# A change to a kernel

A Trainium2 kernel in raw Bass. Each change is traced through the code before it is run; then its result is given, and at the end why.

## The inputs

From the reference program:

~~~python
D_MODEL = 1024
BATCH = 1
SEQ = 512
DEPTH = 1
HEAD_DIM = 64
A_HEADS = 6
A_BRANCHES = ((128, 1), (512, 4), (2048, 16))
B_HEADS = 4
B_KEY_DIM = 32
B_VAL_DIM = 64
B_GATE_RANK = 16
B_GATE_TAU = 16.0
B_CHUNK = 16
C_HEADS = 6
C_BLOCK = 256
C_TOPK = 3
C_QCHUNK = 16
REL_BUCKETS = 32
REL_MAX_DIST = 2048
D_FF = 4 * D_MODEL
EPS = 1e-6
NEG_INF = -1e30
A_WIDTH = A_HEADS * HEAD_DIM
B_QK = B_HEADS * B_KEY_DIM
B_WIDTH = B_HEADS * B_VAL_DIM
C_WIDTH = C_HEADS * HEAD_DIM
MIX_WIDTH = A_WIDTH + B_WIDTH + C_WIDTH
IN_SIZES = (A_WIDTH, A_WIDTH, A_WIDTH, B_QK, B_QK, B_WIDTH, B_WIDTH, B_GATE_RANK, C_WIDTH, C_WIDTH, C_WIDTH)
IN_WIDTH = sum(IN_SIZES)
DEPTH_2 = 2
GRID_W = 64
CTX_LEN = 256
MLA_HEADS = 8
QK_NOPE = 64
QK_ROPE = 32
V_HEAD = 64
Q_LORA = 384
KV_LORA = 256
AXIS_ROPE = QK_ROPE // 2
ROPE_BASE = 10000.0
Q_BLOCK = 128
FNET_GROUPS = 4
FNET_GROUP_W = 64
FNET_W = FNET_GROUPS * FNET_GROUP_W
HYENA_W = 256
HYENA_CONV = 3
FILTER_EMB = 33
FILTER_ORDER = 64
OFF_Q = 0
def setup_inputs(seed=0):
    out = dict(first_inputs(seed))
    for name, value in second_inputs(seed + 1).items():
        if name != "x":
            out[name + "_2"] = value
    return out
def setup_inputs(seed=0):
    import zlib
    import numpy as np
    out = dict(_drawn_inputs(seed))
    spreads = {}
    factors = {'norm1_w': 3.53,
     'gla_b_a': 3.81,
     'gla_norm_w': 8.0,
     'norm2_w': 3.112,
     'final_norm_w': 2.7,
     'ctx_2': 4.752,
     'norm1_g_2': 3.416,
     'q_norm_g_2': 8.0,
     'kv_norm_g_2': 8.0,
     'hy_conv_b_2': 8.0,
     'hy_b1_2': 7.602,
     'hy_freq_2': 8.0,
     'hy_b2_2': 5.654,
     'norm2_g_2': 4.334}
    for name, (base, spread) in spreads.items():
        noise = np.random.default_rng([zlib.crc32(name.encode()), seed]).standard_normal(out[name].shape)
        drawn = base * np.exp(spread * noise) if base else spread * noise
        out[name] = __import__('jax').numpy.asarray(drawn.astype(out[name].dtype))
    for name, factor in factors.items():
        out[name] = (out[name] * factor).astype(out[name].dtype)
    return out
~~~

## The kernel

This version passes the check below. Parts that the changes do not touch are left out, as marked.

~~~python
import math
from contextlib import ExitStack
import numpy as np
import concourse.bass as bass
from concourse import mybir
F32 = mybir.dt.float32
F32R = mybir.dt.float32r
ALU = mybir.AluOpType
ACT = mybir.ActivationFunctionType
AX = mybir.AxisListType
P = 128
D = 1024
KT = D // P
S = 512
SC = 256
T2 = S + SC
DH = 64
EPS = 1e-6
A_HEADS = 6
B_HEADS, B_DK, B_DV, B_RANK, B_CHUNK, B_TAU = 4, 32, 64, 16, 16, 16.0
C_HEADS = 6
NCHUNK = S // B_CHUNK
# ... lines 23 to 26 left out
NOPE, ROPE = 64, 32
# ... lines 28 to 36 left out
STRIP = 640
def rel_bucket(n):
    n = np.maximum(n, 0)
    exact = REL_BUCKETS // 2
    logv = (np.log(np.maximum(n, 1).astype(np.float32) / exact) / np.float32(math.log(REL_MAX / exact)))
    large = np.minimum(exact + (logv * (REL_BUCKETS - exact)).astype(np.int32), REL_BUCKETS - 1)
    return np.where(n < exact, n, large)
def shape_constants():
    f64 = np.float64
    c = {}
    c["ident"] = np.eye(P)
    c["row"] = np.tile(np.arange(11) == 5, (P, 1)).astype(f64)
# ... lines 49 to 55 stand in the diff
    c["bucket_of"][:REL_BUCKETS] = np.arange(REL_BUCKETS)[:, None] == rel_bucket(dist)[None, :]
    times = (dist <= 128) * 1.0 + (dist % 4 == 0) + (dist % 16 == 0)
    log_a = np.where((dist >= 0) & (times > 0), np.log(np.maximum(times, 1)), NEG)
    c["log_reach"] = np.zeros((P, STRIP))
    c["log_reach"][:A_HEADS] = log_a
    c["log_reach"][A_HEADS:A_HEADS + C_HEADS] = np.where(dist >= 0, 0.0, NEG)
    inv = (np.float32(10000.0) ** (-np.arange(0, 16, 2, dtype=np.float32) / 16)).astype(np.float32)
    tok = np.arange(S)
    ang = np.concatenate([(tok // 64).astype(np.float32)[:, None] * inv, (tok % 64).astype(np.float32)[:, None] * inv], 1)
    j = np.arange(ROPE)
    which = j // 16 * 8 + j % 8
    c["rope"] = np.tile(np.cos(ang)[:, which].T, (P // ROPE, 1))
    c["rope_sin"] = np.tile(np.sin(ang)[:, which].T, (P // ROPE, 1))
    first_half = np.where(np.arange(P) % 16 < 8, 1.0, -1.0)
    c["sign"] = np.stack([-first_half, first_half], 1)
    g = np.arange(P)
    same = g[:, None] // 64 == g[None, :] // 64
# ... lines 73 to 80 stand in the diff
    return np.ascontiguousarray(table.reshape(k // P, P, m).transpose(1, 0, 2).reshape(P, -1))
def sequence_tables():
    out = {}
    for L, name in ((S, "x"), (SC, "c")):
        t = np.arange(L)
# ... lines 86 to 102 left out
        ang = (np.float32(2.0 * math.pi) * t.astype(np.float32)[:, None] / np.float32(L) * fr).astype(np.float32)
# ... lines 104 to 143 left out
    def did(self, name, key):
        name, part = PART_OF.get(name, (name, None))
        key = key if part is None else (part, key)
        assert (name, key) not in self.at, (name, key)
        self.counts[name] = self.counts.get(name, 0) + 1
        self.at[name, key] = self.counts[name]
        return self.sem(name), 1
    def when(self, name, key):
        name, part = PART_OF.get(name, (name, None))
        key = key if part is None else (part, key)
        return self.sem(name), (self.known[name, key] if self.known else 1)
# ... lines 155 to 157 left out
    def did(self):
        self.total += 16
        return self.sem, 16
def build(nc, dr, out_t, plan, known):
    with ExitStack() as top:
        led = Ledger(nc, top, known)
        did, when = led.did, led.when
# ... lines 165 to 177 left out
        C = {n: keep("c_" + n, [P, CONST_W[n]]) for n in CONSTS if n not in ("bucket_of", "log_reach", "rope_sin")}
# ... lines 179 to 188 left out
        def place(name, shape, offset, dtype=F32):
            assert arena + offset + 4 * int(np.prod(shape[1:])) <= nc.sbuf_usable_end, name
            return nc.alloc_sbuf_tensor_at(name, shape, dtype, offset=arena + offset)
        HS_1 = place("normed_1", [P, 2, KT, S], 0, F32R)
        V = place("values", [P, S // P, D], 32768)
# ... lines 194 to 196 left out
        bucket_of = place("c_bucket_of", [P, STRIP], 70656)
        log_reach = place("c_log_reach", [P, STRIP], 73216)
# ... lines 199 to 201 left out
                 [again(f"att_prob_odd_{i}", [(i + 1) * P], kept, at)
                  for i, (kept, at) in enumerate((("s_fw1", 0), ("c_dft64", 0), ("s_fw3", 4 * S), ("c_rope", 0)))]]
        ST = [place("strips_0", [P, S], 86016), place("strips_1", [P, S], 88064), again("strips_2", [S], "s_fw3"), B_[:, 4, :]]
        cond_in = place("cond_in", [P, 3, 2 * KT], 86016)
        att_st = place("att_stat", [P, 8, 4], 110784)
# ... lines 207 to 214 stand in the diff
        gla["state"] = beside("state", [NCHUNK, DH], 0)
        mix_6, mix_7 = tile("mix_6", 7), tile("mix_7", 8)
        HS_T1 = place("mix_split_1", [P, 2, KT, S], 0, F32R)
        G1 = place("hidden_1", [P, 2, 2 * GROUP, S], 32768, F32R)
        act_tmp_1 = place("hidden_tmp_1", [P, 2, S], 65536)
# ... lines 220 to 238 left out
        VH = place("v_heads", [P, 2, MH * 2 * DH], 73760, F32R)
# ... lines 240 to 259 left out
        psum = top.enter_context(nc.psum_tensor("psum", [P, 8, 512], F32))
# ... lines 261 to 268 left out
        def bank(b, w=512, n=1):
            if n == 1:
                return psum[:, b, 0:w]
            return psum[:, b:b + 2, :].rearrange("p b w -> p (b w)")[:, 0:w]
# ... lines 273 to 279 left out
        bank_of = {}
# ... lines 281 to 314 left out
        MOD_LATE = [(t, half) for half in range(2) for t in range(48)]
# ... lines 316 to 326 left out
        def in1_kept(i, b):
            dst, src = in1_home(i), psum[:, b, :]
            if i not in [q for q, _ in PAIRS]:
                return dst, src
            dst, src = (x.rearrange("p (b c) -> p b c", c=P) for x in (dst, src))
            return dst[:, :, ::-1], src
# ... lines 333 to 338 left out
            return IN1[BEFORE + u] if BEFORE + u < len(IN1) else None
        GATE, VT, PAIR, KTOK, U_AT, CARRY, GATES, ROOTS = 4, 14, 18, 50, 53, 81, (105, 113), 102
        SPLIT_MIX = {113: 0, 114: 1, 115: 2, 116: 5, 117: 6, 118: 3, 119: 4}
        OUT_ORDER, OUT_CUTS = [0, 1, 2, 5, 6, 3, 4, 7], (2, 4, 6, 7)
        def gap_step(h):
            s = (h - PAIR + 3) // 2
            return s if (h - PAIR) % 2 and 0 <= s < B_CHUNK else None
        def u_step(h):
            g, r = divmod(h - U_AT, 6)
            return 4 * g + r if 0 <= g < 4 and r < 4 else None
# ... lines 349 to 354 stand in the diff
            pr, r = divmod(h - CARRY - 7 - n, 8)
            return pr if r == 0 and 0 <= pr < 2 else None
        def prob_columns(u, i):
            x = att_pt[u % 2]
            if i == 0:
                return x[:, 0:P].unsqueeze(1)[:, :, ::-1]
# ... lines 361 to 453 left out
        def tensor_program(pe):
# ... lines 455 to 528 left out
            def product_as_made(tag, tiles, x, ranges, x_ready, evac, bs, at, order=range(KT), places=None, ends=True):
                for k in range(KT + 1):
                    if k < KT:
                        pe.wait_ge(*when(*x_ready(k)[0]))
                    for parts, kk in ((((0, 0), (1, 0)), k), (((0, 1),), k - 1)):
# ... lines 534 to 537 left out
                        for (i, _), b, load in zip(tiles, bs, at):
# ... lines 539 to 543 left out
                            for part_w, part_x in parts:
                                for r, (lo, hi) in enumerate(ranges):
                                    to, c = (r, 0) if places is None else places[r]
# ... lines 547 to 645 left out
            def project_values(half, banks):
                for t in range(4):
                    bank_of["v1", half, t] = banks[t]
                for s in range(4):
                    j = split_at[use_load("w_v1", (half, s), split=True)]
                    pe.wait_ge(*when(lo_of(j), j))
                    for jj in range(2):
# ... lines 653 to 659 left out
                        if jj:
                            m.then_inc(*did("gemm", ("v1", half, s)))
# ... lines 662 to 665 left out
            def linear_at(h):
                def home(step):
                    b = bank_of["gla", step] = take(1, "gla")
                    wait_bank(b)
                    return b
                if h == GATE:
                    b = home("gate")
                    pe.wait_ge(*when(*in1_keep(16)))
                    m = pe.matmul(bank(b), small["w_a2"][0:B_RANK, :], B_[0:B_RANK, 4, :], start=True, stop=True)
                    m.then_inc(*did("gla_pe", "gate"))
                    freed[b] = [("gla_vec", "z")]
                if h in (VT, VT + 2):
                    f = (h - VT) // 2
                    b = home(("vt", f))
                    for t in range(4):
                        pe.wait_ge(*when("in1_vec" if t % 2 else "in1_act", ("v", 0, t)))
                        m = pe.transpose(psum[:, b, t * P:(t + 1) * P], V[:, t, f * P:(f + 1) * P], C["ident"][:, :])
                    m.then_inc(*did("gla_pe", ("vt", f)))
                    freed[b] = [("gla_vec" if f else "gla_act", ("vt", f))]
                if PAIR <= h < PAIR + 2 * B_CHUNK:
                    s, pr = divmod(h - PAIR, 2)
                    n = NCHUNK * (B_CHUNK - s)
                    b = home(("pairs", s, pr))
                    pe.wait_ge(*when("gla_pool", ("qk_decay", s)))
                    m = pe.matmul(bank(b, n), C["spread"][64 * pr:64 * pr + 64, :], gla["decays"][64 * pr:64 * pr + 64, s % 2, 0:n],
                                  start=True, stop=True)
                    m.then_inc(*did("gla_pe", ("pairs", s, pr)))
                    freed[b] = [("gla_vec", ("times_v", s, pr))]
                if h == KTOK:
                    b = home("ktok")
                    pe.wait_ge(*when("gla_pool", "k_end"))
                    for t in range(4):
                        m = pe.transpose(psum[:, b, t * P:(t + 1) * P], gla["kt"][:, t * P:(t + 1) * P], C["ident"][:, :])
                    m.then_inc(*did("gla_pe", "ktok"))
                    freed[b] = [("gla_act", "ktok")]
                if u_step(h) is not None:
                    i = u_step(h)
# ... lines 703 to 715 stand in the diff
                    if part + pr == 0:
                        pe.wait_ge(*when("gla_vec", ("state", NCHUNK - 1)))
                        pe.wait_ge(*when("gla_pool", "q_in"))
                    for n in range(max(1, 4 * part), 4 * part + 4):
                        for hd in (2 * pr, 2 * pr + 1):
                            r0 = 64 * (hd % 2)
                            m = pe.matmul(psum[r0:r0 + DH, b, n * B_CHUNK:(n + 1) * B_CHUNK], gla["state"][32 * hd:32 * hd + 32, n - 1, :],
                                          gla["eb"][32 * hd:32 * hd + 32, n * B_CHUNK:(n + 1) * B_CHUNK], start=True, stop=True)
                    if part == 7:
                        m.then_inc(*did("gla_pe", ("carried", pr)))
                        freed[b] = [("gla_vec", ("whole", pr))]
                if carry_after(h, 4) is not None:
                    pr = carry_after(h, 4)
                    b = home(("mean", pr))
                    pe.wait_ge(*when("gla_vec", ("square", pr)))
                    m = pe.matmul(bank(b), C["mean64"][:, :], gla["vT"][:, pr, :], start=True, stop=True)
                    m.then_inc(*did("gla_pe", ("mean", pr)))
                    freed[b] = [("gla_vec", ("mean", pr))]
            def logits(n):
                p, i = ATT[n][0] // 2, ATT[n][1]
                bs = [take(1, "row") for _ in range(2)]
# ... lines 737 to 740 left out
                for j, b in enumerate(bs):
                    bank_of["att", "logits", n + j] = b
                    q, keys = (QK[64 * j:64 * j + DH, p % 2, side, :] for side in range(2))
# ... lines 744 to 756 left out
            def values(p):
# ... lines 758 to 761 left out
                if p == 0:
                    for half in range(2):
                        for t in range(4):
                            pe.wait_ge(*when("in1_vec" if t % 2 else "in1_act", ("v", half, t)))
# ... lines 766 to 1308 left out
        def vector_program(ve):
# ... lines 1310 to 1351 left out
            def normed_steps(tag, HS, ranges, gain, shift, what="spread", at=0):
# ... lines 1353 to 1382 left out
                        ve.scalar_tensor_tensor(out=x[:, a:z], in0=x[:, a:z], scalar=gain(t), in1=bank(bank_of[tag, "spread"] + r, z - a),
                                                op0=ALU.mult, op1=ALU.mult).then_inc(*did(tag + "_vec", ("scaled", t, r)))
# ... lines 1385 to 1415 left out
            def late_modulation():
                yield
                for n, (t, half) in enumerate(MOD_LATE):
                    if n % 2 == 0:
                        yield
                    if t == 0:
                        ve.wait_ge(late_cond_sem, 32 * (half + 1))
# ... lines 1423 to 1442 left out
            def strips_at(h):
                if h == 3:
                    ve.wait_ge(*when("strips_pe", "rows"))
                    ve.tensor_tensor(bias_rows[0:NH, :], bank(2, STRIP, 2)[0:NH, :], log_reach[0:NH, :], ALU.add).then_inc(*did("strips_vec", "rows"))
            def linear_at(h):
                Bc, la, kt, eb, VT_, ACC, D1, E_ = (gla[n] for n in ("b", "la", "kt", "eb", "vT", "acc", "decays", "mul"))
                ST_ = gla["state"]
                Q = B_[:, 0, :]
                if h == GATE:
                    ve.wait_ge(*when("gla_pe", "gate"))
                    ve.tensor_scalar(la[:, :], bank(bank_of["gla", "gate"]), vec("gla_b"), None, ALU.add).then_inc(*did("gla_vec", "z"))
                    ve.wait_ge(*when(*in1_keep(6)))
                    ve.tensor_scalar(Q, Q, B_DK ** -0.5, None, ALU.mult).then_inc(*did("gla_vec", "q_scaled"))
                if h == GATE + 2:
                    ve.wait_ge(*when("gla_act", "softplus"))
                    ve.scalar_tensor_tensor(out=la[:, :], in0=la[:, :], scalar=0.0, in1=eb[:, :], op0=ALU.min, op1=ALU.subtract).then_inc(*did("gla_vec", "log_gate"))
                    ve.wait_ge(*when("gla_vec", "log_gate"))
                    ve.tensor_scalar(la[:, :], la[:, :], 1.0 / B_TAU, None, ALU.mult).then_inc(*did("gla_vec", "log_decay"))
                    ve.wait_ge(*when("gla_vec", "log_decay"))
                    ve.wait_ge(inputs_rest.sem, REST)
                    ve.tensor_tensor_scan(Bc[:, :], C["not_first"][:, :], la[:, :], 0.0, ALU.mult, ALU.add).then_inc(*did("gla_vec", "b"))
                if h == VT + 3:
                    ve.wait_ge(*when("gla_pe", ("vt", 1)))
                    ve.tensor_copy(VT_[:, 1, :], bank(bank_of["gla", ("vt", 1)])).then_inc(*did("gla_vec", ("vt", 1)))
                if PAIR <= h < PAIR + 2 * B_CHUNK:
                    s, pr = divmod(h - PAIR, 2)
                    w, n = B_CHUNK - s, NCHUNK * (B_CHUNK - s)
                    b = bank_of["gla", ("pairs", s, pr)]
                    ve.wait_ge(*when("gla_pe", ("pairs", s, pr)))
                    if s == 0:
                        ve.wait_ge(*when("gla_act", ("vt", 0)))
                        ve.wait_ge(*when("gla_vec", ("vt", 1)))
                        ve.tensor_tensor(ACC[:, pr, :], bank(b), VT_[:, pr, :], ALU.mult).then_inc(*did("gla_vec", ("times_v", s, pr)))
                    else:
                        ve.wait_ge(*when("gla_vec", ("add", s - 1, pr) if s > 1 else ("times_v", 0, pr)))
                        ve.tensor_tensor(cut(E_[:, pr, :], s), bank(b, n).rearrange("p (c w) -> p c w", w=w), ch(VT_[:, pr, :])[:, :, 0:w],
                                         ALU.mult).then_inc(*did("gla_vec", ("times_v", s, pr)))
                        ve.wait_ge(*when("gla_vec", ("times_v", s, pr)))
# ... lines 1481 to 1483 left out
                if s is not None:
                    j, w = s % 2, B_CHUNK - s
                    if s > 1:
                        ve.wait_ge(*when("gla_pe", ("pairs", s - 2, 1)))
                    elif s == 0:
                        ve.wait_ge(*when("gla_vec", "b"))
                        ve.wait_ge(*when("n1_pool", ("lo", KT - 1, 0)))
                        ve.wait_ge(*when("n1_vec", ("lo", KT - 2, 0)))
                    ve.tensor_tensor(cut(D1[:, j, :], s), ch(Bc[:, :])[:, :, s:], ch(Bc[:, :])[:, :, 0:w], ALU.subtract).then_inc(*did("gla_vec", ("gap", s)))
                if u_taken(h) is not None:
# ... lines 1494 to 1500 stand in the diff
                            continue
                        if n == 1:
                            ve.wait_ge(*when("gla_act", "decay"))
                        ve.wait_ge(*when("gla_vec", ("state", n - 1)))
                        ve.scalar_tensor_tensor(out=ST_[:, n, :], in0=ST_[:, n - 1, :], scalar=gla["dec"][:, n:n + 1], in1=u, op0=ALU.mult,
                                                op1=ALU.add).then_inc(*did("gla_vec", ("state", n)))
                if carry_after(h, 1) is not None:
                    pr = carry_after(h, 1)
                    ve.wait_ge(*when("gla_pe", ("carried", pr)))
                    ve.wait_ge(*when("gla_vec", ("add", B_CHUNK - 1, pr)))
                    ve.tensor_tensor(ACC[:, pr, B_CHUNK:], psum[:, bank_of["gla", ("carried", pr)], B_CHUNK:], ACC[:, pr, B_CHUNK:], ALU.add).then_inc(*did("gla_vec", ("whole", pr)))
                    ve.wait_ge(*when("gla_vec", ("whole", pr)))
                    ve.tensor_tensor(VT_[:, pr, :], ACC[:, pr, :], ACC[:, pr, :], ALU.mult).then_inc(*did("gla_vec", ("square", pr)))
                if carry_after(h, 5) is not None:
                    pr = carry_after(h, 5)
                    ve.wait_ge(*when("gla_pe", ("mean", pr)))
                    ve.tensor_scalar(VT_[:, pr, :], bank(bank_of["gla", ("mean", pr)]), EPS, None, ALU.add).then_inc(*did("gla_vec", ("mean", pr)))
                if h in (ROOTS + 2, ROOTS + 3):
                    pr = h - ROOTS - 2
                    ve.wait_ge(*when("gla_act", ("root", pr)))
                    ve.scalar_tensor_tensor(out=VT_[:, pr, :], in0=VT_[:, pr, :], scalar=vec("gla_norm", pr), in1=ACC[:, pr, :], op0=ALU.mult,
                                            op1=ALU.mult).then_inc(*did("gla_vec", ("normed", pr)))
                if h - 2 in GATES:
                    pr = GATES.index(h - 2)
                    x = (la, kt)[pr]
                    ve.wait_ge(*when("gla_pool", ("gate_one", pr)))
                    ve.reciprocal(x[:, :], x[:, :]).then_inc(*did("gla_vec", ("gate_inverse", pr)))
                if h - 4 in GATES:
                    pr = GATES.index(h - 4)
                    ve.wait_ge(*when("gla_pool", ("gate", pr)))
                    ve.wait_ge(*when("gla_vec", ("normed", pr)))
                    ve.tensor_tensor(B_[:, 2 + pr, :], (la, kt)[pr][:, :], VT_[:, pr, :], ALU.mult).then_inc(*did("gla_vec", ("mix", pr)))
# ... lines 1533 to 1552 left out
            def prob_t(n):
# ... lines 1554 to 1559 left out
                ve.tensor_copy(prob_columns(u, i), bank(bank_of["att", "turn", n], (i + 1) * P).rearrange("p (t q) -> p t q", q=P)).then_inc(*did("att_vec", ("probT", n)))
            def mix(p):
# ... lines 1562 to 1564 left out
                ve.tensor_copy(mix_1(p if p < 3 else p + 2), two(bank(bank_of["att", "values", p]))).then_inc(*did("att_vec", ("mix", p)))
# ... lines 1566 to 2036 left out
            def attention_2(l):
# ... lines 2038 to 2048 left out
                    ve.tensor_tensor(QH[64:96, h % 3, 0:S], x, C["rope"][m:m + 32, :], ALU.mult).then_inc(*did(tag + "_vec", ("q_cos", h)))
# ... lines 2050 to 2062 left out
                            ve.tensor_copy(q_turn[:, lo:hi], psum[:, bank_of[tag, "rope", p, r], 0:hi - lo]).then_inc(*did(tag + "_vec", ("rope", p, r)))
# ... lines 2064 to 2102 left out
                def mix(hv):
                    u, n0 = halves[hv]
                    h, q = units[u][0], units[u][1] + items[n0][1] * P
                    r0 = 64 * (h % 2)
# ... lines 2107 to 2148 left out
        def scalar_program(ac):
            at = [0]
            def split_hi(upto):
                while at[0] <= upto and at[0] < len(loads):
# ... lines 2153 to 2160 left out
                    ac.copy(WS[:, j % SPLIT_RING, 0, 0:w], ring_of(i, 0, w)).then_inc(*did("split_hi", j))
            def stage(name, index):
                split_hi(load_at[name, index] + AHEAD)
            def fetch(dst, src, group):
                ac.dma_start(dst, src).then_inc(*group.did())
            def square(tag, n, src, dsts, a, z, gain=1.0):
# ... lines 2167 to 2169 left out
                ac.activation(dst[:, a:z], src[:, a:z], ACT.Square, scale=gain).then_inc(*did(tag + "_act", ("square", n)))
            def root(tag, nt, n, factor=1, c=0):
                ac.wait_ge(*when(tag + "_pe", "sums"))
                ac.activation(sum_rows(nt, c), psum[0:nt, bank_of[tag, "sums"], 0:P], ACT.Sqrt, bias=vec("eps", 0 if factor == 1 else 1, nt),
                              scale=factor / n).then_inc(*did(tag + "_act", ("root", c)))
            def square_part(norm, n, p):
# ... lines 2176 to 2178 left out
                ac.activation(SQ[:, min(n, 1), a:z], X[:, n, a:z], ACT.Square, scale=1.0).then_inc(*did(square_tag(norm, n, p) + "_act", ("square", n)))
# ... lines 2180 to 2186 left out
            def root_table(n, x=None):
                ac.activation(rs[:, 0:1], vec("eps") if x is None else x, ACT.Sqrt).then_inc(*did("table_act", n))
# ... lines 2189 to 2191 left out
            def normed_steps(tag, HS, ranges, shift, at=0):
                for t in range(KT):
                    for r, (a, z) in enumerate(ranges):
                        tmp, hi = scaled_at(tag, t, a, z), HS[:, 0, t, a - at:z - at]
                        ac.wait_ge(*when(tag + "_vec", ("scaled", t, r)))
                        if shift is None:
                            ac.copy(hi, tmp).then_inc(*did(tag + "_act", ("hi", t, r)))
                            continue
                        ac.activation(hi, tmp, ACT.Identity, bias=shift(t, r), scale=1.0).then_inc(*did(tag + "_act", ("hi", t, r)))
                        if t % 2:
                            if t > 1:
                                ac.wait_ge(*when(tag + "_pool", ("lo", t - 2, r)))
                            ac.activation(SQF[:, a:z], tmp, ACT.Identity, bias=shift(t, r), scale=1.0).then_inc(*did(tag + "_act", ("whole", t, r)))
                    yield
            def linear_at(h):
                Bc, la, kt, eb, VT_, D1 = (gla[n] for n in ("b", "la", "kt", "eb", "vT", "decays"))
                if h == GATE + 1:
                    ac.wait_ge(*when("gla_vec", "z"))
                    ac.activation(eb[:, :], la[:, :], ACT.Abs).then_inc(*did("gla_act", "abs"))
                    ac.wait_ge(*when("gla_act", "abs"))
                    ac.activation(eb[:, :], eb[:, :], ACT.Exp, scale=-1.0).then_inc(*did("gla_act", "exp"))
                    ac.wait_ge(*when("gla_act", "exp"))
                    ac.activation(eb[:, :], eb[:, :], ACT.Ln, bias=1.0).then_inc(*did("gla_act", "softplus"))
                if h == GATE + 4:
                    ac.wait_ge(*when("gla_vec", "b"))
                    ac.activation(gla["dec"][:, :], ch(Bc[:, :])[:, :, B_CHUNK - 1], ACT.Exp).then_inc(*did("gla_act", "decay"))
                    ac.activation(eb[:, :], Bc[:, :], ACT.Exp).then_inc(*did("gla_act", "exp_b"))
                if h == GATE + 5:
                    ac.wait_ge(*when("gla_pool", "to_end"))
                    ac.activation(kt[:, :], kt[:, :], ACT.Exp).then_inc(*did("gla_act", "exp_to_end"))
                if h == VT + 1:
                    ac.wait_ge(*when("gla_pe", ("vt", 0)))
                    ac.copy(VT_[:, 0, :], bank(bank_of["gla", ("vt", 0)])).then_inc(*did("gla_act", ("vt", 0)))
                s = gap_step(h)
                if s is not None:
                    j, n = s % 2, NCHUNK * (B_CHUNK - s)
                    ac.wait_ge(*when("gla_vec", ("gap", s)))
# ... lines 2229 to 2235 stand in the diff
                        ac.activation(VT_[:, pr, :], VT_[:, pr, :], ACT.Ln).then_inc(*did("gla_act", ("log", pr)))
                    for pr in range(2):
                        ac.wait_ge(*when("gla_act", ("log", pr)))
                        ac.activation(VT_[:, pr, :], VT_[:, pr, :], ACT.Exp, scale=-0.5).then_inc(*did("gla_act", ("root", pr)))
                if h in GATES:
                    pr = GATES.index(h)
                    ac.wait_ge(*when(*in1_keep((8, 9)[pr])))
                    if pr == 0:
                        ac.wait_ge(*when("gla_pe", ("u", 15)))
                    ac.activation((la, kt)[pr][:, :], B_[:, 2 + pr, :], ACT.Exp, scale=-1.0).then_inc(*did("gla_act", ("gate_exp", pr)))
            def split_mix_1(t):
                if t in (3, 4):
                    ac.wait_ge(*when("gla_vec", ("mix", t - 3)))
                else:
                    p = t if t < 3 else t - 2
                    ac.wait_ge(*when("att_act" if p % 2 else "att_vec", ("mix", p)))
                if t == 0:
                    ac.wait_ge(*when("gemm", ("in1", IN1[-1])))
                ac.copy(two(HS_T1[:, 0, t, :]), mix_1(t)).then_inc(*did("mix1_act", ("hi", t)))
            def exps(n):
# ... lines 2256 to 2258 left out
                ac.activation(x[:, :], x[:, :], ACT.Exp, bias=att_st[:, n % 8, 0:1], scale=1.0,
                              accum_out=att_st[:, n % 8, 1:2]).then_inc(*did("att_act", ("exp", n)))
            def prob(n):
# ... lines 2262 to 2264 left out
                ac.activation(x[:, :], x[:, :], ACT.Identity, scale=att_st[:, n % 8, 3:4]).then_inc(*did("att_act", ("prob", n)))
            def prob_t(n):
# ... lines 2267 to 2272 left out
                ac.copy(prob_columns(u, i), bank(bank_of["att", "turn", n], (i + 1) * P).rearrange("p (t q) -> p t q", q=P)).then_inc(*did("att_act", ("probT", n)))
            def mix(p):
# ... lines 2275 to 2277 left out
                ac.copy(mix_1(p if p < 3 else p + 2), two(bank(bank_of["att", "values", p]))).then_inc(*did("att_act", ("mix", p)))
            def mixers():
# ... lines 2280 to 2297 left out
                def keep(i):
                    if IN1.index(i) % 2 == 0:
# ... lines 2300 to 2302 left out
                        ac.copy(*in1_kept(i, bank_of["in1", i])).then_inc(*did("in1_act", ("keep", i)))
# ... lines 2304 to 2308 left out
                ac.activation(cond_in[:, 1, :], cond_in[:, 0, :], ACT.Exp, scale=-1.0).then_inc(*did("cond_act", "exp"))
# ... lines 2310 to 2315 left out
                for half in range(2):
                    for s in range(4):
                        stage("w_v1", (half, s))
                        half_tick()
                        if s == 3:
                            ac.wait_ge(*when("gemm", ("v1", half, 3)))
                            for t in (0, 2):
                                ac.copy(V[:, t, half * 512:(half + 1) * 512], bank(bank_of["v1", half, t])).then_inc(*did("in1_act", ("v", half, t)))
# ... lines 2324 to 2515 left out
            def in_projection_2(l):
# ... lines 2517 to 2522 left out
                def evac(i):
                    _, kind, j = IN2[i]
                    for r, (a, z) in enumerate(in2_span(l, i)):
                        ps = psum[:, bank_of[tag, i] + r, 0:z - a]
                        if kind == "conv":
                            ac.wait_ge(*when("gemm", (tag, i)))
                            ac.activation(U[:, j, a:z], ps, ACT.Identity, bias=vecs[:, cb + j:cb + j + 1],
                                          scale=vecs[:, cw + 6 + j:cw + 7 + j]).then_inc(*did(tag + "_act", ("conv", j, r)))
# ... lines 2531 to 2614 left out
            def attention_2(l):
# ... lines 2616 to 2621 left out
                def make_pair(p):
# ... lines 2623 to 2625 left out
                    for r, (lo, hi) in enumerate(RG):
                        ac.wait_ge(*when(tag + "_pe", ("q", p, r)))
                        for h in (2 * p, 2 * p + 1):
                            if h > 2:
                                ac.wait_ge(*when(tag + "_pe", ("logits", last_logits[h - 3])))
                            half = psum[64 * (h % 2):64 * (h % 2) + 64, bank_of[tag, "q", p, r], 0:hi - lo]
# ... lines 2632 to 2662 left out
                def prob_t(n):
                    i, hv = items[n][1], halves.index((items[n][0], n - items[n][1] % 2))
                    for g, gn in mla_turns(l, n):
# ... lines 2666 to 2668 left out
                        ac.copy(mla_pt[:, hv % 2, 0, g:g + gn, i % 2 * P:(i % 2 + 1) * P],
                                bank(bank_of[tag, "turn", n, g], gn * P).rearrange("p (t q) -> p t q", q=P)).then_inc(*did(tag + "_act", ("probT", n, g)))
                def mix(hv):
# ... lines 2672 to 2674 left out
                    ac.copy(mla_lo[0:DH, hv % 2, :], psum[DH:P, bank_of[tag, "values", hv], 0:2 * P]).then_inc(*did(tag + "_act", ("mix_low", hv)))
# ... lines 2676 to 2693 left out
            def block_2(l):
# ... lines 2695 to 2698 left out
                else:
                    normed_split("n3", HS_2X, X1, shift)
                    ac.wait_ge(*when("n3_pe", ("final", 0)))
                    ac.copy(final_rows[:, :], bank(bank_of["n3", "final"])).then_inc(*did("n3_act", "final"))
# ... lines 2703 to 2713 left out
        def gpsimd_program(po):
# ... lines 2715 to 2730 left out
            def normed_steps(tag, HS, ranges, shift, at=0):
                for t in range(KT):
                    for r, (a, z) in enumerate(ranges if t % 2 else ()):
                        po.wait_ge(*when(tag + "_act", ("hi" if shift is None else "whole", t, r)))
# ... lines 2735 to 2753 left out
            def linear_at(h):
                Bc, la, kt, eb, D1 = (gla[n] for n in ("b", "la", "kt", "eb", "decays"))
                if h == GATE + 4:
                    last_b = ch(Bc[:, :])[:, :, B_CHUNK - 1:B_CHUNK].broadcast_to([P, NCHUNK, B_CHUNK])
                    po.wait_ge(*when("gla_vec", "b"))
                    po.tensor_tensor(ch(kt[:, :]), last_b, ch(Bc[:, :]), ALU.subtract).then_inc(*did("gla_pool", "to_end"))
                if h == GATE + 5:
                    po.wait_ge(*when("gla_act", "exp_b"))
                    po.tensor_tensor(eb[:, :], eb[:, :], B_[:, 0, :], ALU.mult).then_inc(*did("gla_pool", "q_in"))
                if h == GATE + 6:
                    po.wait_ge(*when("gla_act", "exp_to_end"))
                    po.wait_ge(*when(*in1_keep(7)))
                    po.tensor_tensor(kt[:, :], kt[:, :], B_[:, 1, :], ALU.mult).then_inc(*did("gla_pool", "k_end"))
                s = gap_step(h)
                if s is not None:
                    j, w = s % 2, B_CHUNK - s
                    x = cut(D1[:, j, :], s)
                    po.wait_ge(*when("gla_act", ("decay", s)))
# ... lines 2772 to 2787 stand in the diff
                    po.wait_ge(*when("gla_act", ("gate_exp", pr)))
                    po.tensor_scalar(x[:, :], x[:, :], 1.0, None, ALU.add).then_inc(*did("gla_pool", ("gate_one", pr)))
                if h - 3 in GATES:
                    pr = GATES.index(h - 3)
                    x = (la, kt)[pr]
                    po.wait_ge(*when("gla_vec", ("gate_inverse", pr)))
                    po.tensor_tensor(x[:, :], x[:, :], B_[:, 2 + pr, :], ALU.mult).then_inc(*did("gla_pool", ("gate", pr)))
# ... lines 2795 to 2798 left out
            def mixers():
# ... lines 2800 to 2815 left out
                for half in range(2):
# ... lines 2817 to 2915 left out
            def attention_2(l):
# ... lines 2917 to 2927 left out
                if l == 0:
                    po.memset(QH[96:128, :, S:T2], 0.0).then_inc(*did(tag + "_pool", "no_turn"))
                    for h in range(MH):
                        m = 32 * (h % 4)
                        po.wait_ge(*when(tag + "_pool", ("q_context", h - 1) if h else "no_turn"))
                        po.wait_ge(*when(tag + "_vec", ("rope", h // 4 * 2, 1)))
# ... lines 2934 to 2965 left out
        def sync_program(sy):
            at = [0]
            def fill(upto):
                while at[0] <= upto and at[0] < len(loads):
# ... lines 2970 to 2978 left out
                    src = dr[name][index % 1000] if name == "tables" else dr[name][index[0]] if name == "w_uv" else dr[name][index]
                    sy.dma_start(ring_of(i, 0, w), src if w == SLOT else src[:, 0:w]).then_inc(ring_sem[i % RING], 16)
# ... lines 2981 to 2987 left out
                sy.dma_start(X[:, 2 * i:2 * i + 2, 0:S], dr["x_t"][:, 2 * i:2 * i + 2, :]).then_inc(x_sem[i], 16)
            fill(2)
            sy.dma_start(cond_in[:, 0, :].rearrange("p (v j) -> p v j", v=2), dr["cond"].rearrange("v (p j) -> p v j", p=P)).then_inc(cond_in_sem, 16)
            for name in ("rel_bias", "w_a2"):
                sy.dma_start(small[name][0:small_rows[name], :], dr[name]).then_inc(*inputs_rest.did())
# ... lines 2993 to 2999 stand in the diff
            sy.wait_ge(rows_sem, 16)
            sy.wait_ge(cond_saved_sem, 16)
            for u in range(NH):
                strip = bass.AP(tensor=ROWS.tensor, offset=ROWS.offset + u * STRIP, ap=[[1, P], [1, S]])
                if u > 1:
                    fill(load_at["w_in1", IN1[min(BEFORE + u, len(IN1) - 1)]] + AHEAD)
                if u == 3:
                    sy.wait_ge(*when("gla_pe", "gate"))
# ... lines 3008 to 3012 left out
            for v in range(2):
                sy.dma_start(cond[:, v, :], COND[v:v + 1, :].broadcast_to([P, D])).then_inc(mod_cond, 16)
# ... lines 3015 to 3024 left out
            for n, (t, half) in enumerate(MOD_LATE):
                if n % 2 == 0:
                    fill(places[n // 2 + 1] + RING)
                if t == 0:
                    if half:
                        sy.wait_ge(*when("late_vec", ("dot", n - 1)))
                    for v in range(2):
                        sy.dma_start(late_cond[:, v, :], COND[v:v + 1, 512 * half:512 * half + 512].broadcast_to([P, 512])).then_inc(late_cond_sem, 16)
                if n > 2:
                    sy.wait_ge(*when("late_vec", ("dot", n - 3)))
                sy.dma_start(late_ring[:, n % 3, :], dr["w_mod"][1, t][:, 512 * half:512 * half + 512]).then_inc(late_sem[n % 3], 16)
# ... lines 3036 to 3124 left out
def kernel(**inputs):
# ... lines 3126 to 3128 left out
    def blank():
        nc = bacc.Bacc("TRN2", target_bir_lowering=False, num_devices=1)
        dr = {n: nc.dram_tensor("in_" + n, a.shape, F32, kind="ExternalInput").ap() for n, a in arrays.items()}
        return nc, dr, nc.dram_tensor("out_t", (P, KT, S), F32, kind="ExternalOutput").ap()
# ... lines 3133 to 3138 left out
~~~

## The check

Each version is built for the chip and then run in the instruction-level simulator with its race detector on. The run must end, and the outputs must be finite and agree with the reference within bounds. A version can fail by a data race, a semaphore race, a deadlock, NaN or inf, wrong values, a read of memory that it has not written, or a refusal by the build. The simulator fills memory that was never written with NaN and refuses most reads of bytes that still belong to an earlier tile.

## Change 1, to the kernel above

~~~diff
--- before.py
+++ after.py
@@ -49,7 +49,7 @@
     two = (np.arange(P)[:, None] // 32 % 2) == (np.arange(P)[None, :] // 64)
     c["spread"] = two.astype(f64)
     c["mean64"] = (np.arange(P)[:, None] // 64 == np.arange(P)[None, :] // 64) / 64.0
-    c["in_chunk"] = (np.arange(P)[:, None] // B_CHUNK == np.arange(P // B_CHUNK)[None, :]).astype(f64)
+    c["chunk_of"] = (np.arange(P)[:, None] // B_CHUNK % 4 == np.arange(4)[None, :]).astype(f64)
     c["not_first"] = np.tile((np.arange(S) % B_CHUNK != 0).astype(f64), (P, 1))
     dist = S - 1 - np.arange(STRIP)
     c["bucket_of"] = np.zeros((P, STRIP))
@@ -73,8 +73,8 @@
     a = 2 * np.pi * ((g[:, None] % 64) * (g[None, :] % 64) % 64) / 64
     c["dft64"] = np.concatenate([np.cos(a) * same, np.sin(a) * same], 1)
     return {k: v.astype(np.float32) for k, v in c.items()}
-CONSTS = ["ident", "row", "spread", "mean64", "in_chunk", "not_first", "bucket_of", "log_reach", "rope", "rope_sin", "sign", "dft64"]
-CONST_W = {"ident": P, "row": 11, "spread": P, "mean64": P, "in_chunk": P // B_CHUNK, "not_first": S,
+CONSTS = ["ident", "row", "spread", "mean64", "chunk_of", "not_first", "bucket_of", "log_reach", "rope", "rope_sin", "sign", "dft64"]
+CONST_W = {"ident": P, "row": 11, "spread": P, "mean64": P, "chunk_of": 4, "not_first": S,
            "bucket_of": STRIP, "log_reach": STRIP, "rope": S, "rope_sin": S, "sign": 2, "dft64": 2 * P}
 def slots_of(table):
     k, m = table.shape
@@ -207,8 +207,8 @@
         tile = lambda name, i, n=1: place("gla_" + name, [P, n, S] if n > 1 else [P, S], 92352 + 2048 * i)
         gla = {"b": place("gla_b", [P, S], 90176), "dec": place("gla_dec", [P, NCHUNK], 92224), "la": tile("la", 0), "kt": tile("kt", 1),
                "eb": tile("eb", 2), "vT": tile("vT", 3, 2), "acc": tile("acc", 5, 2)}
-        gla["ktok"] = place("gla_ktok", [P, 4, P], 92352)
-        gla["vm"] = [gla["vT"][:, 0, :], gla["vT"][:, 1, :], gla["kt"][:, :]]
+        by_tile = lambda x: x.rearrange("p (t c) -> p t c", c=P)
+        gla["ktok"] = [place("gla_ktok", [P, 4, P], 92352), by_tile(gla["kt"][:, :]), by_tile(gla["vT"][:, 0, :]), by_tile(gla["vT"][:, 1, :])]
         beside = lambda name, shape, at: nc.alloc_sbuf_tensor_at("gla_" + name, [P, *shape], F32, offset=squares_at + at)
         gla["decays"] = beside("decays", [2, S], 0)
         gla["mul"] = beside("mul", [2, S], 4096)
@@ -349,6 +349,9 @@
         def u_taken(h):
             g, r = divmod(h - U_AT, 6)
             return g if 0 <= g < 4 and r == 4 else None
+        def u_place(n):
+            t, c = divmod(n, 8)
+            return ("u", t // 2, c // 4), (t % 2 * 4 + c % 4) * DH
         def carry_step(h):
             return divmod(h - CARRY, 8) if 0 <= h - CARRY < 16 else None
         def carry_after(h, n):
@@ -703,13 +706,19 @@
                     t, hd = divmod(i, B_HEADS)
                     if i == 0:
                         pe.wait_ge(*when("gla_act", "ktok"))
-                    b = home(("u", t)) if hd == 0 else bank_of["gla", ("u", t)]
-                    pe.wait_ge(*when("gla_pool", ("vm", i)))
-                    m = pe.matmul(psum[32 * hd:32 * hd + 32, b, :], gla["ktok"][:, t, 32 * hd:32 * hd + 32], gla["vm"][i % 3],
-                                  start=True, stop=True)
+                    if i % 8 == 0:
+                        for half in range(2):
+                            home(("u", t // 2, half))
+                    for c in range(4):
+                        for half in range(2):
+                            d, r0 = (hd + c + 2 * half) % B_HEADS, 64 * half
+                            to, at_c = u_place(8 * t + 4 * half + c)
+                            m = pe.matmul(psum[32 * d:32 * d + 32, bank_of["gla", to], at_c:at_c + DH], gla["ktok"][c][r0:r0 + 64, t, 32 * d:32 * d + 32],
+                                          V[r0:r0 + 64, t, d * DH:(d + 1) * DH], start=True, stop=True)
                     m.then_inc(*did("gla_pe", ("u", i)))
-                    if hd == B_HEADS - 1:
-                        freed[b] = [("gla_vec", ("state", 8 * t + 7))]
+                    if i % 8 == 7:
+                        for half in range(2):
+                            freed[bank_of["gla", ("u", t // 2, half)]] = [("gla_vec", ("state", 8 * t + 7))]
                 if carry_step(h) is not None:
                     pr, part = carry_step(h)
                     b = home(("carried", pr)) if part == 0 else bank_of["gla", ("carried", pr)]
@@ -1494,7 +1503,8 @@
                     t = u_taken(h)
                     ve.wait_ge(*when("gla_pe", ("u", 4 * t + 3)))
                     for n in range(8 * t, 8 * t + 8):
-                        u = psum[:, bank_of["gla", ("u", t)], n % 8 * DH:(n % 8 + 1) * DH]
+                        to, at_c = u_place(n)
+                        u = psum[:, bank_of["gla", to], at_c:at_c + DH]
                         if n == 0:
                             ve.wait_ge(*when("gla_vec", ("add", B_CHUNK - 1, 1)))
                             ve.tensor_copy(ST_[:, 0, :], u).then_inc(*did("gla_vec", ("state", 0)))
@@ -2229,7 +2239,12 @@
                     ac.activation(D1[:, j, 0:n], D1[:, j, 0:n], ACT.Exp).then_inc(*did("gla_act", ("decay", s)))
                 if h == KTOK + 1:
                     ac.wait_ge(*when("gla_pe", "ktok"))
-                    ac.copy(gla["ktok"][:, :, :].rearrange("p t c -> p (t c)"), bank(bank_of["gla", "ktok"])).then_inc(*did("gla_act", "ktok"))
+                    for c in range(4):
+                        if c == 2:
+                            ac.wait_ge(*when("gla_vec", ("times_v", B_CHUNK - 1, 1)))
+                        m = ac.activation(gla["ktok"][c][:, :, :].rearrange("p t c -> p (t c)"), bank(bank_of["gla", "ktok"]), ACT.Identity,
+                                          scale=C["chunk_of"][:, c:c + 1])
+                    m.then_inc(*did("gla_act", "ktok"))
                 if h == ROOTS:
                     for pr in range(2):
                         ac.wait_ge(*when("gla_vec", ("mean", pr)))
@@ -2772,16 +2787,6 @@
                     po.tensor_tensor(x, x, ch(B_[:, 0, :])[:, :, s:], ALU.mult).then_inc(*did("gla_pool", ("q_decay", s)))
                     po.wait_ge(*when("gla_pool", ("q_decay", s)))
                     po.tensor_tensor(x, x, ch(B_[:, 1, :])[:, :, 0:w], ALU.mult).then_inc(*did("gla_pool", ("qk_decay", s)))
-                if u_step(h + 2) is not None:
-                    i = u_step(h + 2)
-                    t, hd = divmod(i, B_HEADS)
-                    if i > 2:
-                        po.wait_ge(*when("gla_pe", ("u", i - 3)))
-                    else:
-                        po.wait_ge(*when("gla_pe", "ktok") if i == 2 else when("gla_vec", ("times_v", B_CHUNK - 1, 1)))
-                    src = V[:, t, hd * DH:(hd + 1) * DH].unsqueeze(1).broadcast_to([P, P // B_CHUNK, DH])
-                    po.tensor_tensor(gla["vm"][i % 3].rearrange("p (n v) -> p n v", v=DH), src,
-                                     C["in_chunk"][:, :].unsqueeze(2).broadcast_to([P, P // B_CHUNK, DH]), ALU.mult).then_inc(*did("gla_pool", ("vm", i)))
                 if h - 1 in GATES:
                     pr = GATES.index(h - 1)
                     x = (la, kt)[pr]
@@ -2993,7 +2998,7 @@
             sy.dma_start(bucket_of[:, :], dr["c_bucket_of"]).then_inc(*inputs_strips.did())
             sy.dma_start(log_reach[:, :], dr["c_log_reach"]).then_inc(*inputs_strips.did())
             fill(4)
-            for n in ("in_chunk", "sign", "not_first", "spread", "mean64"):
+            for n in ("chunk_of", "sign", "not_first", "spread", "mean64"):
                 sy.dma_start(C[n][:, :], dr["c_" + n]).then_inc(*inputs_rest.did())
             sy.dma_start(small["fw2"][0:small_rows["fw2"], :], dr["fw2"]).then_inc(*inputs_rest.did())
             fill(load_at["w_in1", filler(1)])
~~~

### Trace

1. The diff, in order.
 - `in_chunk` [P,8] becomes `chunk_of` [P,4], in the constants, `CONSTS` and `CONST_W`.
 - `gla["ktok"]` becomes four [P,4,128] views: offset 92352, kt, and vT 0 and 1. `gla["vm"]` goes.
 - `u_place` maps a chunk to a bank key and a column.
 - PE: each u step issues eight K=64 matmuls into two banks held for two token tiles, freed at `i % 8 == 7`.
 - Vector: the state steps read through `u_place`.
 - ACT: one copy becomes four masked activations, with one increment.
 - Pool: the `vm` block goes, with its waits.
 - Sync: the DMA list carries the new name.

2. Is the arithmetic the same? Partition p of tile t lies in chunk p//16, that is half p//64 and c = (p//16)%4. `chunk_of[p,c]` is 1 exactly for that c. Copy c therefore keeps chunks c and 4+c of each tile, and `r0 = 64*half` picks one of them. For t=1, half=1, c=2, n is 14; `u_place(14)` gives t=1, c=6, key ("u",0,1), column (4+2)*64=384. The last, n=31, gives ("u",1,1) at 448, ending at 512, the bank's width. Over hd=0..3, `d=(hd+c+2*half)%4` takes every head once. For i=0 the d values are 0,2,1,3,2,0,3,1. All 32 chunks × 4 heads are written before the read, so no NaN remains in the columns read.

3. Are the matmuls legal? Stationary is [64,32] and moving is [64,64], both F32 starting at partition 0 or 64. The output starts at partition 32d in one bank, 64 columns wide. The Trainium skill on TensorE asks for row and column positions at 0/32/64/96 matching these starts, which holds.

4. Can two row tiles meet in one bank? The PSUM page states that different row tiles may not write one bank at once. `half` selects both r0 and the bank key, so rows 0-63 reach only ("u",·,0) and rows 64-127 only ("u",·,1). `start=True` clears bits over the bank's quadrant, not data, and each product is a single matmul, so earlier columns survive. This closes in the code.

5. Who writes the four copies, and what did they hold?
 - Copy 0 lies over la. Its scan reader precedes "b", which precedes to_end, exp_to_end, k_end and the PE transposes that ACT waits for with `"ktok"`.
 - Copy 1 lies over kt. The same transposes read kt, and `ac.wait_ge(*when("gla_pe", "ktok"))` stands before the write.
 - Copies 2 and 3 lie over vT. The last vT product is times_v(15,1), at h=49, and ACT waits for that at c==2, h=51. The vector's h=49 work needs decay(15) from h=45, so that wait closes no cycle.

6. Is one ACT increment enough for four writes? Only the fourth activation raises "ktok", while PE reads all four buffers. The skill describes the ScalarE queue as strict FIFO; the four are independent, same-shaped streams through one pipe, and the fourth is last. None reads what another wrote, so the same-engine read-after-write hazard does not arise. The page gives no separate completion statement for ACT, so a small doubt remains.

7. Is `chunk_of` loaded before ACT reads it? The reader moved from Pool to ACT. ACT waited for "b" at GATE+4=8, and the vector waited `inputs_rest.sem, REST` before the scan that raises "b". The DMA is in that same group, with the same number of members. REST's value stands in a left-out line; `not_first`, which that wait already serves, comes later in the same list.

8. Is V ready for PE? The removed Pool block read V columns 0..255. PE now reads these, and at h=14 it waited for ("v",0,t) for all four t. Those increments cover columns 0..511.

9. Who overwrites the copies later? The vector's square writes vT at h=89, after its own wait for ("u",15) at h=75. ACT's gate exponentials write la and kt at 105 and 113; the first waits `("u", 15)`, and ACT issues the second later. The removed Pool waits protected only vm, which no longer exists.

10. Bank taking: `home` is called twice at h=53 and twice at h=65. The existing mean(0) at h=92 is taken while carried(1), h=89..96, is open, so the group serves at least two live banks. At 65 a reused u bank carries `("state", 15)`, which the vector issues at h=63. Either rotation order has its releaser earlier in the step order, so no cycle shows. `take` itself is left out.

11. Does a reader meet a writer inside a bank? At h=57 the vector waits u(3) and reads columns 0..255 of both banks for states 0..7. At h=59 PE begins i=4, writing columns 256..511 of the same banks. No printed wait on ("state",7) stands before i=4, because `home` runs only at i%8==0. The bytes are disjoint, yet the skill's collision rule goes by bank × quadrant. The same holds for tiles 2 and 3, at h=69 against h=71.

12. What spaces the two apart? Two filler steps lie between them. PE in those steps also issues attention transposes, whose banks are released by vector and ACT steps; those waits are in left-out lines. The state chain is eight small dependent operations, and PE reaches i=4 only after the work of steps 57 and 58. Step 11 thus shows a missing direct wait, with an indirect order that the printed lines neither give nor refute. No byte is shared, so values cannot go wrong through ordinary overlap.

13. Weighing: arithmetic, coverage, row-tile separation, buffer reuse and constant loading all close. The riskiest new access is the t=1 write into a bank whose t=0 half the vector reads. Its bytes are closed by `(t % 2 * 4 + c % 4) * DH`, while its timing rests on the two-step distance. A bank conflict is the one serious way to fail, and is possible rather than certain. The forecast is a narrow pass.

Verdict before the run: it passes the check (chance of passing: 57 in 100).

### Result

The version failed with a data race.

~~~text
PsumBankConflict: PSUM bank conflict (core 0): DVE READ(psum) and the earlier PE WRITE(psum) both use PSUM bank 2, partitions 0-31, and nothing orders them: the earlier instruction is PE instruction #612 and engine DVE is only synchronized with PE instructions through #607.
Prior Instruction I-973 :  PE Matmult out=[dt.float32@psum_set+1280:[[4096, 32], [1, 64]]] in=[dt.float32@values_75_set+1024:[[4096, 64], [1, 64]], dt.float32@gla_ktok_103_set+128:[[512, 64], [1, 32]]] start_tensor_calc=True stop_tensor_calc=True tile_size=(64, 32) tile_position=(0, 0) 
Current Instruction I-13714 : DVE TensorCopy wait:S[gla_vec]>=84 out=[dt.float32@gla_state_106_set:[[2048, 128], [1, 64]]] in=[dt.float32@psum_set+1024:[[4096, 128], [1, 64]]]  update:S[gla_vec]++1
~~~

## Trying a fix

Step 11 found this: PE #612 writes bank 2 from offset 1280, column 256, for `i=4`, while DVE's state 0 copy reads from 1024, synchronized through #607. PE must wait for the even tile's last state, 7 or 23, before `i=4` or `i=12`; separate banks by tile would mix row halves.

~~~diff
--- before.py
+++ after.py
@@ -710,4 +710,6 @@
                         for half in range(2):
                             home(("u", t // 2, half))
+                    if i % 8 == 4:
+                        pe.wait_ge(*when("gla_vec", ("state", 8 * t - 1)))
                     for c in range(4):
                         for half in range(2):
~~~

At h=59 and h=71 PE now waits for states 7 and 23, which the vector issues at h=57 and h=69 after u(3) and u(11), so every read of both banks precedes the next tile's writes. The main new risk is a cycle through a left-out vector wait between those steps, but `home` already waits on similarly close vector steps. Bank takes, bytes and increments are unchanged. A later fault hidden by this one remains possible. Chance of passing: 87 in 100.

The patched version passed the check.

The run confirms that the two waits, for states 7 and 23, order both pairs; it was not run on a chip. The patch cures the fault and keeps the packing, giving up the overlap of `i=4` and `i=12`, and of the PE work queued behind them, with the preceding tile's reads. That `home` already waits on close vector steps rests on left-out lines. "separate banks by tile would mix row halves" holds for two banks, not for four.

## Why change 1 failed

The rule is the PSUM page's: accesses by different engines to one bank and 32-partition quadrant must be ordered by the kernel, even at disjoint columns. Before the change, `home(("u", t)) if hd == 0` gave each tile its own take and release check, so the next tile did not write a bank still being read. By the same page a real overlap raises PSUM_COLLISION and mostly returns wrong reads, so outputs on a chip could be wrong (not run).

The trace in hindsight. Step 11 found the conflict exactly, and step 12 then excused it. It assumed that two filler steps and releases of unrelated banks might order the engines, although distance in issue is not order.

The printed code was enough to make this the leading fault. Each state after 0 waits for `("state", n - 1)`, so the vector can lag, while `if i % 8 == 0` leaves i=4 without a bank wait.

Step 12's last sentence is also false: the PSUM page says that colliding readers mostly get wrong data, disjoint columns included. Step 13 is right that the bytes are disjoint and that a bank conflict is the serious way to fail, but it lets the timing rest on "the two-step distance", which orders nothing.

The doubt left in step 6, one increment for four activations, concerns code that the patch does not touch, and the patched version passed the simulator.

To carry over. When a change packs results that used separate PSUM banks into one bank, check that every read waits for the last matmul into that bank and quadrant, or that later matmuls wait for the read; disjoint columns do not help.
